# A change to a kernel

A Trainium2 kernel in Tile for eight cores. Each change is traced through the code before it is run; then its result is given, and at the end why.

## The inputs

From the reference program:

~~~python
D_MODEL = 1024
BATCH = 1
SEQ = 256
DEPTH = 2
GRID_W = 64
N_MIXERS = 2
NORM_EPS = 1e-6
ROPE_THETA = 10000.0
RET_HEADS = 4
RET_DK = 256
RET_DV = 512
RET_QK = RET_HEADS * RET_DK
RET_V = RET_HEADS * RET_DV
RET_CHUNK = 128
ATT_HEADS = 8
ATT_KV_HEADS = 2
ATT_HD = 128
ATT_GROUP = ATT_HEADS // ATT_KV_HEADS
ATT_Q = ATT_HEADS * ATT_HD
ATT_KV = ATT_KV_HEADS * ATT_HD
Q_BLOCK = 128
D_FF = 2816
N_EXPERTS = 8
TOP_K = 2
D_FF_EXPERT = 3584
kernel_name = 'hybrid_retention_gqa_moe_adaln_encoder'
_drawn_inputs = setup_float32
def setup_float32(seed: int = 0) -> dict:
    key = jax.random.key(0)
    ks = iter(jax.random.split(key, 40))
    D = D_MODEL
    def nrm(shape, scale):
        return jax.random.normal(next(ks), shape, jnp.float32) * scale
    def gain(n):
        return 1.0 + nrm((n,), 0.02)
    a = 5.0 + jnp.arange(RET_HEADS, dtype=jnp.float32)
    base_logit = jnp.log(2.0 ** a - 1.0)
    inp = {}
    inp['x'] = nrm((BATCH, SEQ, D), 1.0)
    inp['c'] = nrm((BATCH, D), 1.0)
    inp['l0_ada_w'] = nrm((D, 6 * D), 0.5 * D ** -0.5)
    inp['l0_ada_b'] = nrm((6 * D,), 0.01)
    inp['l0_norm1_g'] = gain(D)
    inp['l0_norm2_g'] = gain(D)
    inp['l0_ret_w_in'] = nrm((D, 2 * RET_QK + 2 * RET_V), D ** -0.5)
    inp['l0_ret_decay_logit'] = base_logit[None, :] + nrm((2, RET_HEADS), 0.01)
    inp['l0_ret_gn_g'] = gain(RET_V)
    inp['l0_ret_w_out'] = nrm((RET_V, D), RET_V ** -0.5)
    inp['l0_ffn_w_gate'] = nrm((D, D_FF), D ** -0.5)
    inp['l0_ffn_w_up'] = nrm((D, D_FF), D ** -0.5)
    inp['l0_ffn_w_down'] = nrm((D_FF, D), D_FF ** -0.5)
    inp['l1_ada_w'] = nrm((D, 6 * D), 0.5 * D ** -0.5)
    inp['l1_ada_b'] = nrm((6 * D,), 0.01)
    inp['l1_norm1_g'] = gain(D)
    inp['l1_norm2_g'] = gain(D)
    inp['l1_attn_w_qkv'] = nrm((D, ATT_Q + 2 * ATT_KV), D ** -0.5)
    inp['l1_attn_q_norm_g'] = gain(ATT_HD)
    inp['l1_attn_k_norm_g'] = gain(ATT_HD)
    inp['l1_attn_w_out'] = nrm((ATT_Q, D), ATT_Q ** -0.5)
    inp['l1_moe_w_router'] = nrm((D, N_EXPERTS), D ** -0.5)
    inp['l1_moe_b_router'] = nrm((N_EXPERTS,), 0.01)
    inp['l1_moe_w_gate'] = nrm((N_EXPERTS, D, D_FF_EXPERT), D ** -0.5)
    inp['l1_moe_w_up'] = nrm((N_EXPERTS, D, D_FF_EXPERT), D ** -0.5)
    inp['l1_moe_w_down'] = nrm((N_EXPERTS, D_FF_EXPERT, D), D_FF_EXPERT ** -0.5)
    inp['final_ada_w'] = nrm((D, 2 * D), 0.5 * D ** -0.5)
    inp['final_ada_b'] = nrm((2 * D,), 0.01)
    inp['final_norm_g'] = gain(D)
    return inp
def setup_float32(seed=0):
    import zlib
    import numpy as np
    out = dict(_drawn_inputs(seed))
    spreads = {}
    factors = {'l0_ada_b': 3.97,
     'l0_norm1_g': 5.802,
     'l0_norm2_g': 5.995,
     'l0_ret_gn_g': 6.686,
     'l1_ada_b': 4.733,
     'l1_norm1_g': 8.0,
     'l1_norm2_g': 18.632,
     'l1_attn_q_norm_g': 8.0,
     'l1_attn_k_norm_g': 8.0,
     'l1_moe_b_router': 29.209,
     'final_ada_b': 4.39,
     'final_norm_g': 7.756}
    for name, (base, spread) in spreads.items():
        noise = np.random.default_rng([zlib.crc32(name.encode()), seed]).standard_normal(out[name].shape)
        drawn = base * np.exp(spread * noise) if base else spread * noise
        out[name] = jnp.asarray(drawn.astype(out[name].dtype))
    for name, factor in factors.items():
        out[name] = (out[name] * factor).astype(out[name].dtype)
    return out
def setup_inputs():
    return {k: jnp.asarray(v).astype(jnp.bfloat16) for k, v in setup_float32(0).items()}
~~~

## The kernel

This version passes the check below. Parts that the changes do not touch are left out, as marked.

~~~python
import math
import ml_dtypes
import numpy as np
from concourse import bass, mybir
BF = mybir.dt.bfloat16
F32 = mybir.dt.float32
F16 = mybir.dt.float16
I32 = mybir.dt.int32
ACT = mybir.ActivationFunctionType
ALU = mybir.AluOpType
AX = mybir.AxisListType
ENG = mybir.EngineType
EPS = 1e-6
ALL8 = ("core_a", "core_b", "hbm")
QUAD = ("core_a", "core_b")
def input_shard_spec():
    return {
        "final_ada_w": (None, ALL8),
        "final_ada_b": (ALL8,),
        "l0_ret_gn_g": (ALL8,),
        "l0_ret_w_out": (ALL8, None),
        "l0_ffn_w_gate": (None, ALL8),
# ... lines 23 to 29 left out
def _tables():
    seq = 256
    row = np.repeat(np.arange(4, dtype=np.float32), 64)
    col = np.tile(np.arange(64, dtype=np.float32), 4)
    def axial(dim):
        half = dim // 2
        q = half // 2
        fr = 10000.0 ** (-np.arange(0, q, dtype=np.float32) * 2.0 / half)
        c, s = [], []
        for pos in (row, col):
            ang = pos[:, None] * fr[None, :]
            c += [np.cos(ang), np.cos(ang)]
            s += [-np.sin(ang), np.sin(ang)]
        return np.concatenate(c, 1), np.concatenate(s, 1)
    def tm(a):
        return a.reshape(2, 128, -1).transpose(1, 0, 2).reshape(128, -1)
# ... lines 46 to 50 left out
    ident = np.eye(128, dtype=np.float32)
# ... lines 52 to 55 left out
    iota = np.tile(np.arange(1, 257, dtype=np.float16)[None, :], (128, 1))
    bf = ml_dtypes.bfloat16
    return c0.astype(bf), c1.astype(np.float16), ca32, iota
def kernel(tc, ins, outs):
    nc = tc.nc
    out = outs[0]
    V, S, P, G, D = nc.vector, nc.scalar, nc.tensor, nc.gpsimd, nc.sync
# ... lines 63 to 67 left out
    SLOT = 14336
    NSLOT = 8
    with tc.sbuf_pool(name="main", bufs=1) as pool:
        cur = [0]
        def at(off, shape, dt, name):
            return pool.tile(shape, dt, name=name, tag=name, offset=off)
        def size(shape, dt):
            n = int(np.prod(shape[1:])) * {BF: 2, F16: 2, F32: 4, I32: 4}[dt]
            return (n + 31) // 32 * 32
        class Region:
            def __init__(self, lo, hi):
                self.lo = self.p = lo
                self.hi = hi
            def t(self, shape, dt, name):
                o = self.p
                self.p += size(shape, dt)
                assert self.p <= self.hi, (name, self.p, self.hi)
                return at(o, shape, dt, name)
            def sub(self, n):
                o = self.p
                self.p += n
                assert self.p <= self.hi, (self.p, self.hi)
                return Region(o, o + n)
        root = Region(0, 207 * 1024)
        per = root.sub(17664)
        rem = root.sub(34 * 1024)
        tmpA = root.sub(17920)
        wdnr = root.sub(6144)
        ring = root.sub(SLOT * 7)
        c0 = per.t([128, 256], BF, "c0")
        ident = c0[:, 0:128]
        tri = c0[:, 128:256]
        ident16 = per.t([128, 128], F16, "ident16")
        onesm = per.t([128, 128], BF, "onesm")
        ones1 = per.t([128, 128], BF, "ones1")
        iota = per.t([128, 256], F16, "iota")
        catab = per.t([128, 2, 2, 128], F16, "catab")
        mods0 = per.t([128, 4], F32, "mods0")
        mods1 = per.t([128, 6], F32, "mods1")
        own5 = per.t([128, 5], F32, "own5")
        pay0 = per.t([128, 2], F32, "pay0")
        pay0b = per.t([128, 4], F32, "pay0b")
        pay1 = per.t([128, 2], F32, "pay1")
        pay1b = per.t([128, 4], F32, "pay1b")
        payf = per.t([128, 10], F32, "payf")
        flat1 = per.t([128, 64], F32, "flat1")
        vrow = per.t([84, 128], BF, "vrow")
        vrow0 = per.t([56, 128], BF, "vrow0")
# ... lines 116 to 123 left out
        shb = per.t([128, 8, 2], BF, "shb")
        xsT = per.t([128, 256], F32, "xsT")
        x1T = per.t([128, 256], F32, "x1T")
        x2T = per.t([128, 256], F32, "x2T")
        shfB = per.t([128, 1024], F16, "shfB")
        brt = per.t([128, 8], F32, "brt")
        brow = per.t([128, 8], BF, "brow")
        wr = per.t([128, 8], BF, "wr")
        wrs = per.t([128, 8], F16, "wrs")
        sh3 = per.t([128, 1], BF, "sh3")
        grow = per.t([128, 4, 128], F32, "grow")
        r16 = per.t([128, 2], F32, "r16")
        x3t = per.t([128, 2, 128], F32, "x3t")
        bgu = per.t([128, 6], F32, "bgu")
        epsr = per.t([128, 1], F32, "epsr")
        l16 = per.t([128, 1], F32, "l16")
        wzero = per.t([128, 512], BF, "wzero")
        epsr5 = per.t([128, 1], F32, "epsr5")
        stz = per.t([128, 16], F32, "stz")
        m0AG = rem.t([128, 8, 2], F32, "m0AG")
        m0bAG = rem.t([128, 8, 4], F32, "m0bAG")
        m1AG = rem.t([128, 8, 2], F32, "m1AG")
        m1bAG = rem.t([128, 8, 4], F32, "m1bAG")
        mfAG = rem.t([128, 8, 10], F32, "mfAG")
        gnAG = rem.t([128, 8, 16], F32, "gnAG")
# ... lines 149 to 155 left out
        x3AG = rem.t([128, 8, 146], F32, "x3AG")
        rxM = [rem.t([128, 8, 128], BF, f"rxM{t}") for t in range(2)]
        uAG = [rem.t([128, 8, 66], F32, f"uAG{t}") for t in range(2)]
        slot = [Region(ring.lo + i * SLOT, ring.lo + (i + 1) * SLOT) for i in range(7)] + [Region(xx_lo, xx_lo + SLOT)]
        order = [2, 5, 6, 0, 3, 4, 1, 7]
        mid = Region(slot[3].lo, slot[4].hi)
        last = Region(slot[5].lo, slot[6].hi)
        shared = [m0AG, m0bAG, m1AG, m1bAG, mfAG, gnAG, z1AG, x1AG, f1AG, x2AG, oAG, x3AG] + rxM + uAG
        sp = D.partition_id()
        dvp = V.partition_id()
        gpp = G.partition_id()
        gate = [None]
        def load(out, in_, **kw):
            d = D.dma_start(out=out, in_=in_, **kw)
            if gate[0] is not None:
                tc.add_manual_dep(d.ins, gate[0].ins.name, mybir.DependencyInfo(mybir.DependencyClass.Sync, mybir.DependencyReason.DATA), reason="gate")
                gate[0] = None
        def act_table(n):
            S.add_instruction(mybir.InstLoadActFuncSet(name=nc.get_next_instruction_name(), act_func_set_id=n, ins=[], outs=[]))
# ... lines 175 to 192 left out
        wdn = at(wdnr.lo, [128, 3, 1024], BF, "wdn")
        def col(ap, lo, n):
            return ap[:, bass.ds(lo, n)].rearrange("(k p) c -> p k c", p=128)
        man = tc.manual_schedule(engines={ENG.SP, ENG.PE, ENG.DVE, ENG.Activation, ENG.Pool})
        man.__enter__()
        S.dma_start(out=xin[:, 1], in_=ins["x"][0, 128:256, :])
# ... lines 199 to 202 left out
        def vload(q, n):
            o, c = vlist[n]
            q.dma_start(out=vrow[o:o + c], in_=ins[n].rearrange("(i p) -> i p", p=128))
        for n in list(vlist)[:2]:
            vload(G, n)
        S.dma_start(out=c0[:], in_=c0_d[:, :])
# ... lines 209 to 214 left out
        def load_win(i, a=0, b=8):
            load(win[:, a:b, i * 256:(i + 1) * 256], col(ins["l0_ret_w_in"], wbase[i], 256)[:, a:b])
# ... lines 217 to 226 left out
        with tc.collective(replica_groups=[list(range(8))], shared_outs=[t[:] for t in shared], sems=len(shared)) as cc:
            sem_of = {id(t): cc.sems[i] for i, t in enumerate(shared)}
            def send(dst, src, **kw):
                s = sem_of[id(dst)]
                return s, cc.remote_dma_broadcast_einops(dst[:], src, remote_sem=s, **kw)
            def arrive(dst, token):
                cc.wait_inc(*token, acquire=[dst[:]])
            def gather(dst, src):
                s = sem_of[id(dst)]
                inc = cc.remote_dma_broadcast_einops(dst[:], src, remote_sem=s, repeat="R p f -> S p R f")
                cc.wait_inc(s, inc, acquire=[dst[:]])
            def alltoall(dst, src):
                s = sem_of[id(dst)]
                inc = cc.remote_dma_broadcast_einops(dst[:], src, remote_sem=s, rearrange="R p S f -> S p R f")
                cc.wait_inc(s, inc, acquire=[dst[:]])
            def rsq(dst, src, scale=None):
                S.activation(out=dst, in_=src, func=ACT.Ln, scale=1.0 if scale is None else scale, bias=epsr[0:dst.shape[0], :])
                S.activation(out=dst, in_=dst, func=ACT.Exp, scale=-0.5)
            def sigm(t):
                S.activation(out=t, in_=t, func=ACT.Exp, scale=-1.0)
                S.activation(out=t, in_=t, func=ACT.Ln, bias=1.0)
                S.activation(out=t, in_=t, func=ACT.Exp, scale=-1.0)
# ... lines 249 to 251 left out
            def plan_gu(e, c):
                todo.extend([(e, u, c, a, a + 4) for u in range(2) for a in (0, 4)])
# ... lines 254 to 260 left out
            def moe_load(n):
                for e, m, c, a, b in todo[:n]:
                    i = 3 * e + m
                    lo, hi = cuts[c] if m < 2 else (c * 512, c * 512 + 512)
                    rows = 8 if m < 2 else 7
                    if (e, m, c) not in wt:
                        wt[e, m, c] = at(slot[order[i % NSLOT]].lo + lo * rows * 2, [128, rows, hi - lo], BF, f"w{i}_{c}")
                    src = ins[("l1_moe_w_gate", "l1_moe_w_up", "l1_moe_w_down")[m]][e].rearrange("(k p) c -> p k c", p=128)
                    load(wt[e, m, c][:, a:b], src[:, a:b, lo:hi])
                del todo[:n]
            def w_gu(e, u, k, f):
                c = min(f // 2, 2)
                o = f * 128 - cuts[c][0]
                return wt[e, u, c][:, k, o:o + 128]
            with tc.psum_pool(name="psA", bufs=8) as ps, tc.sbuf_pool(name="small", bufs=2) as sm:
                def pt(shape, dt=F32, name="ps"):
                    return ps.tile(shape, dt, name=name, tag="ps")
                def warm(n):
                    pw_ = pt([128, 512], name="pwarm")
                    for _ in range(n):
                        P.matmul(pw_[:], lhsT=wzero[:, 0:128], rhs=wzero[:], start=True, stop=True)
                ssx = sm.tile([128, 2], F32, name="ssx")
                rsx = sm.tile([128, 2], F32, name="rsx")
# ... lines 284 to 294 left out
                def xpose(t):
                    for k in range(8):
                        P.transpose(pxt[k // 2][:, k % 2, t * 128:(t + 1) * 128], xh[:, t, k * 128:(k + 1) * 128], ident16[:])
                def matvec(dst, w, bias, n):
                    pm = pt([128, 8], name="pm")
                    for i in range(n):
                        for k in range(8):
                            P.matmul(pm[:, i:i + 1], lhsT=w[:, k, i * 128:(i + 1) * 128], rhs=cA[:, k:k + 1], start=k == 0, stop=k == 7)
                    return V.tensor_tensor(out=dst, in0=pm[:, 0:n], in1=bias, op=ALU.add)
# ... lines 304 to 335 left out
                DT = sm.tile([128, 512], F32, name="DT", bufs=1)
                DB = sm.tile([128, 512], F32, name="DB", bufs=1, tag="DB")
# ... lines 338 to 352 left out
                vsb = sm.tile([128, 2, 256], F16, name="vsb", tag="gt")
                def vmm(dst, c, t):
                    for k in range(8):
                        P.matmul(dst[:, t], lhsT=hT[:, k, t * 128:(t + 1) * 128], rhs=win[:, k, c:c + 256], start=k == 0, stop=k == 7)
                qkT = at(tmpA.lo, [128, 4, 256], F16, "qkT")
                qrs = []
                for t in range(2):
                    t1 = sm.tile([128, 2, 256], F16, name="t1", bufs=1, tag="t1")
                    t2 = sm.tile([128, 2, 256], F16, name="t2", bufs=1, tag="t2")
                    qr = sm.tile([128, 2, 256], F16, name="qr")
# ... lines 363 to 371 left out
                def qkxpose(t):
                    ptr = pt([128, 4, 128], F16, name="ptr")
                    for a in range(2):
                        for c in range(2):
                            P.transpose(ptr[:, a * 2 + c], qrs[t][:, a, c * 128:(c + 1) * 128], ident16[:])
                    S.copy(out=qkT[:, :, t * 128:(t + 1) * 128], in_=ptr[:])
                xg_ = at(tmpA.lo + 4096, [128, 2, 256], F32, "xg_")
                sg = sm.tile([128, 2, 256], F32, name="sg", bufs=1)
                def sig_gate(t):
                    V.tensor_scalar(out=xg_[:, t], in0=pg[:, t], scalar1=-80.0, scalar2=None, op0=ALU.max)
                    S.activation(out=sg[:, t], in_=xg_[:, t], func=ACT.Exp, scale=-1.0)
                    S.activation(out=sg[:, t], in_=sg[:, t], func=ACT.Ln, bias=1.0)
                    S.activation(out=sg[:, t], in_=sg[:, t], func=ACT.Exp, scale=-1.0)
# ... lines 385 to 392 left out
                sd = sm.tile([128, 2, 256], F16, name="sd", tag="ut")
# ... lines 394 to 423 left out
                gst = sm.tile([128, 2, 2, 6], F32, name="gst", bufs=1)
                mv = sm.tile([128, 2, 2], F32, name="mv", bufs=1)
                rgn = sm.tile([128, 2], F32, name="rgn", bufs=1)
                zt = sm.tile([128, 2, 256], F16, name="zt", tag="qk")
# ... lines 428 to 436 left out
                zT = [sm.tile([128, 256], F16, name=f"zT{c}", tag="av", bufs=3) for c in range(2)]
# ... lines 438 to 445 left out
                def spread(dst, pieces, buf):
                    k = 0
                    for i, p_ in enumerate(pieces):
                        n = p_.shape[1]
                        if i % 2:
                            last_ = V.tensor_copy(buf[:, k:k + n], p_[:])
                        else:
                            S.copy(out=buf[:, k:k + n], in_=p_[:])
                        k += n
                    alltoall(dst, buf[:])
                    gate[0] = last_
                groups = ((0, 1), (2, 3), (4, 5), (6,), (7,))
                def collect(src):
                    p_ = pt([128, 256], name="pc")
                    for r in range(8):
                        P.matmul(p_[:], lhsT=ident16[:], rhs=src[:, r], start=r == 0, stop=r == 7)
                    return p_
# ... lines 463 to 486 left out
                for k in range(8):
                    if k % 3 == 2:
                        S.activation(out=wgs[:, k], in_=wgu[:, k], func=ACT.Copy, scale=aa[:, 8 + k:9 + k])
                    else:
                        V.tensor_scalar(out=wgs[:, k], in0=wgu[:, k], scalar1=aa[:, 8 + k:9 + k], scalar2=None, op0=ALU.mult)
                def resid(dst, src, gate_, pm):
                    last_inst[0] = V.scalar_tensor_tensor(out=dst, in0=pm, scalar=gate_, in1=src, op0=ALU.mult, op1=ALU.add)
                last_inst = [None]
                pc = collect(z1AG)
                xb = sm.tile([128, 256], F16, name="xb")
# ... lines 497 to 511 left out
                warm(4)
                def squares(src, dst):
                    for a, b, on_act in ((0, 2, True), (3, 6, False), (2, 3, True), (6, 8, False)):
                        if on_act:
                            S.activation(out=dst[:, a:b], in_=src[:, a:b], func=ACT.Square)
                        else:
                            V.tensor_tensor(out=dst[:, a:b], in0=src[:, a:b], in1=src[:, a:b], op=ALU.mult)
                sq = at(tmpA.lo, [128, 8, 256], BF, "sq")
                squares(x1AG, sq)
                rb = sm.tile([128, 256], F32, name="rb", bufs=1)
# ... lines 522 to 536 left out
                for c, (a, b) in enumerate(fch):
                    w = b - a
                    gu = sm.tile([128, 2, 256], F32, name="gu", tag="gu")
                    eg = sm.tile([128, 256], F32, name="eg")
                    av = sm.tile([128, 256], F16, name="av", bufs=3)
# ... lines 542 to 555 left out
                pd = [pt([128, len(ks), 256], name="pd") for ks in groups]
                for c, (a, b) in enumerate(fch):
                    w = b - a
                    for ks, p_ in zip(groups, pd):
                        for k in ks:
                            P.matmul(p_[:, k - ks[0]], lhsT=wdn[0:w, c, k * 128:(k + 1) * 128], rhs=avs[c][0][0:w], start=c == 0 and k == ks[0], stop=c == 2 and k == ks[-1])
                pr2 = at(tmpA.lo + 4096, [128, 8, 256], F16, "pr2")
                spread(f1AG, pd, pr2)
                load(adaf[:], ins["final_ada_w"].rearrange("(p k) c -> p k c", k=8))
                moe_load(1)
                bq = sm.tile([128, 256], F32, name="bq", bufs=1, tag="sg")
# ... lines 567 to 572 left out
                bv = sm.tile([128, 1], F32, name="bv", bufs=1)
                matvec(pay1b[:], ada1b, vecT[:, bass.ds(dvp * 4 + 52, 4)], 4)
                gather(m1bAG, pay1b[:])
                S.copy(out=bq[:], in_=pbq[:])
                S.copy(out=bv[:], in_=pbv[:])
                act_table(6)
                gC = sm.tile([128, 2, 2, 128], F16, name="gC", bufs=1, tag="t1")
                gS = sm.tile([128, 2, 2, 128], F16, name="gS", bufs=1, tag="t2")
                def half(ap, r):
                    return ap.rearrange("p a (h r f) -> p a h r f", h=2, r=2)[:, :, :, r]
# ... lines 583 to 587 left out
                xb2 = sm.tile([128, 256], F16, name="xb")
# ... lines 589 to 592 left out
                load(iota[:], io_d[:, :])
                load(wr[:], ins["l1_moe_w_router"][bass.ds(sp * 128, 128), :])
                load(brow[:], ins["l1_moe_b_router"][:].partition_broadcast(128))
                moe_load(6)
                resid(x2T[:], x1T[:], mods0[:, 3:4], pc2[:])
                warm(4)
                V.tensor_copy(flat1[:, 16:48].rearrange("p (r i) -> p r i", i=4), m1bAG[:])
                V.scalar_tensor_tensor(out=aa[:, 24:32], in0=flat1[:, 32:40], scalar=1.0, in1=vecT[:, 16:24], op0=ALU.add, op1=ALU.mult)
                V.tensor_copy(mods1[:], flat1[:, 0:48].rearrange("p (j s) -> p j s", j=6)[:, :, bass.ds(dvp, 1)].rearrange("p j s -> p (j s)"))
                V.tensor_copy(own5[:, 0:4], aa[:, 0:32].rearrange("p (j s) -> p j s", j=4)[:, :, bass.ds(dvp, 1)].rearrange("p j s -> p (j s)"))
                V.tensor_copy(sh3[:], mods1[:, 3:4])
                prow = pt([128, 4, 128], name="prow")
                for i, c in enumerate((mods1[:, 5:6], own5[:, 3:4])):
                    dg = sm.tile([128, 128], F16, name="dg", bufs=4)
                    V.tensor_scalar(out=dg[:], in0=ident16[:], scalar1=c, scalar2=0.0625 if i == 1 else 1.0, op0=ALU.mult, op1=ALU.mult)
                    P.matmul(prow[:, i], lhsT=ones1[:], rhs=dg[:], start=True, stop=True)
                S.copy(out=grow[:, 1:3], in_=prow[:, 0:2])
                warm(3)
                isc = float(128 ** -0.5)
                sq2 = at(tmpA.lo, [128, 8, 256], BF, "sq2")
                squares(x2AG, sq2)
                pq = []
                pr_ = pt([128, 2], name="pr_")
                for t in range(2):
                    p_ = pt([128, 384], name="pq")
                    for k in range(8):
                        if t == 0 and k == 4:
                            for t_ in range(2):
                                for j in range(8):
# ... lines 622 to 624 left out
                r2 = sm.tile([128, 2], F32, name="r2", bufs=1)
                rsq(r2[:], pr_[:])
                qTk = sm.tile([128, 2, 256], F16, name="qTk", tag="qr")
                vt = sm.tile([128, 2, 128], F16, name="vt", bufs=1)
                rq = sm.tile([128, 2, 2], F32, name="rq", bufs=1)
                ssq = sm.tile([128, 2, 2], F32, name="ssq", bufs=1)
                qn = [sm.tile([128, 2, 128], F16, name="qn") for _ in range(2)]
                scq = sm.tile([128, 128], F32, name="scq", bufs=1)
                qks, us_ = [], []
                for t in range(2):
                    qk = sm.tile([128, 2, 128], F16, name="qk")
                    V.scalar_tensor_tensor(out=qk[:].rearrange("p a d -> p (a d)"), in0=pq[t][:, 0:256], scalar=r2[:, t:t + 1], in1=bq[:], op0=ALU.mult, op1=ALU.add)
                    qks.append(qk)
                    E = (V, G)[t]
                    u1 = sm.tile([128, 2, 128], F16, name="u1", tag="gt")
                    u2 = sm.tile([128, 2, 128], F16, name="u2", tag="ut")
# ... lines 641 to 644 left out
                pbr = pt([128, 8], name="pbr")
                P.matmul(pbr[:], lhsT=sh3[:].broadcast_to([128, 128]), rhs=wr[:], start=True, stop=True)
                pmf = pt([128, 8], name="pm")
                for i in range(2):
# ... lines 649 to 651 left out
                for t in range(2):
                    for a in (1, 0):
                        S.activation(out=scq[:], in_=qks[t][:, a], func=ACT.Square, accum_out=ssq[:, t, a:a + 1])
                    rsq(rq[:, t], ssq[:, t], 1.0 / 128.0)
                for t in range(2):
                    u1, u2 = us_[t]
                    V.tensor_tensor(out=u1[:, 1], in0=u1[:, 1], in1=u2[:, 1], op=ALU.add)
                    V.tensor_tensor(out=qn[t][:, 0], in0=u1[:, 0], in1=u2[:, 0], op=ALU.add)
                    V.tensor_scalar(out=qn[t][:, 1], in0=u1[:, 1], scalar1=rq[:, t, 1:2], scalar2=None, op0=ALU.mult)
# ... lines 661 to 671 left out
                rqs = sm.tile([128, 2], F32, name="rqs", bufs=1)
                V.tensor_scalar(out=rqs[:], in0=rq[:, :, 0], scalar1=isc, scalar2=None, op0=ALU.mult)
                pTs = sm.tile([128, 2, 256], F16, name="pTs", tag="qr")
                ppt = [pt([128, 256], F16, name="ppt") for _ in range(2)]
                mx = sm.tile([128, 2], F32, name="mx", bufs=1)
                sme = sm.tile([128, 2], F32, name="sme", bufs=1)
# ... lines 678 to 684 left out
                for it in range(2):
                    V.reduce_max(out=mx[:, it:it + 1], in_=pss_[it][:], axis=AX.X)
                    V.scalar_tensor_tensor(out=mx[:, it:it + 1], in0=mx[:, it:it + 1], scalar=-1.0, in1=rqs[:, it:it + 1], op0=ALU.mult, op1=ALU.mult)
                    pe_ = sm.tile([128, 256], F16, name="pe_", tag="gt")
# ... lines 689 to 692 left out
                for it in range(2):
                    V.reciprocal(out=sme[:, it:it + 1], in_=sme[:, it:it + 1])
                    pn = sm.tile([128, 256], F16, name="pn")
# ... lines 696 to 698 left out
                V.tensor_copy(pTs[:, 0], ppt[0][:])
                S.copy(out=pTs[:, 1], in_=ppt[1][:])
                pov = pt([128, 256], name="pov")
                for jt in range(2):
                    P.matmul(pov[:], lhsT=vt[:, jt], rhs=pTs[:, jt], start=jt == 0, stop=jt == 1)
                ob = sm.tile([128, 256], F16, name="ob", bufs=1)
                gate[0] = V.tensor_scalar(out=ob[:], in0=pov[:], scalar1=bv[:], scalar2=None, op0=ALU.add)
                gather(oAG, ob[:])
                warm(5)
                todo.insert(2, todo.pop(3))
                moe_load(3)
                V.tensor_copy(flat1[:, 48:64].rearrange("p (r i) -> p r i", i=2), mfAG[:, :, 0:2])
                V.reduce_sum(out=brt[:], in_=mfAG[:, :, 2:10].rearrange("p r c -> p c r"), axis=AX.X)
                V.tensor_tensor(out=brt[:], in0=brt[:], in1=brow[:], op=ALU.add)
                V.scalar_tensor_tensor(out=aa[:, 32:40], in0=flat1[:, 56:64], scalar=1.0, in1=vecT[:, 24:32], op0=ALU.add, op1=ALU.mult)
                V.tensor_copy(own5[:, 4:5], aa[:, bass.ds(dvp + 32, 1)])
                prf = pt([128, 128], name="prf")
                dgf = sm.tile([128, 128], F16, name="dg", bufs=4)
                V.tensor_scalar(out=dgf[:], in0=ident16[:], scalar1=own5[:, 4:5], scalar2=0.0625, op0=ALU.mult, op1=ALU.mult)
                P.matmul(prf[:], lhsT=ones1[:], rhs=dgf[:], start=True, stop=True)
                S.copy(out=grow[:, 3], in_=prf[:])
                for h2 in range(2):
                    psf = pt([128, 512], name="psf")
                    for k4 in range(4):
                        k = h2 * 4 + k4
                        dg = sm.tile([128, 128], F16, name="dg", bufs=4)
                        V.tensor_scalar(out=dg[:], in0=ident16[:], scalar1=flat1[:, 48 + k:49 + k], scalar2=None, op0=ALU.mult)
                        P.matmul(psf[:, k4 * 128:(k4 + 1) * 128], lhsT=ones1[:], rhs=dg[:], start=True, stop=True)
                    S.copy(out=shfB[:, h2 * 512:(h2 + 1) * 512], in_=psf[:])
                x3p = sm.tile([128, 146], F32, name="x3p", bufs=1)
                pw = pt([128, 256], name="pw")
                for r in range(8):
                    P.matmul(pw[:], lhsT=wo1[:, r], rhs=oAG[:, r], start=r == 0, stop=r == 7)
                xb3 = sm.tile([128, 256], F16, name="xb")
                resid(xb3[:], x2T[:], mods1[:, 2:3], pw[:])
                sq3 = at(tmpA.lo + 10752, [128, 256], BF, "sq3")
                S.activation(out=sq3[:], in_=xb3[:], func=ACT.Square, scale=1.0 / 32.0)
                pwt = pt([128, 2, 128], F16, name="pwt")
                for t in range(2):
                    P.transpose(pwt[:, t], xb3[:, t * 128:(t + 1) * 128], ident16[:])
                plg = pt([128, 2, 9], name="plg")
                for t in range(2):
                    P.matmul(plg[:, t, 0:8], lhsT=xb3[:, t * 128:(t + 1) * 128], rhs=wrs[:], start=True, stop=True)
                for t in range(2):
                    P.matmul(plg[:, t, 8:9], lhsT=sq3[:, t * 128:(t + 1) * 128], rhs=ones1[:, 0:1], start=True, stop=True)
                V.tensor_tensor(out=x3p[:, 0:128].bitcast(F16).rearrange("p (t d) -> p t d", t=2), in0=pwt[:], in1=grow[:, 2:3].broadcast_to([128, 2, 128]), op=ALU.mult)
                gate[0] = V.tensor_copy(x3p[:, 128:146], plg[:].rearrange("p t e -> p (t e)"))
                gather(x3AG, x3p[:])
                V.tensor_copy(x3t[:], pwt[:])
            tmpB = Region(tmpA.lo, tmpA.hi)
            PT = [tmpB.t([128, 2, 256], BF, f"PT{e}") for e in range(4)]
            Q = tmpB.t([128, 4, 2, 256], F16, "Q")
            moo = tmpB.t([128, 2, 8, 128], BF, "moo")
            ys3 = tmpB.t([128, 2, 1024], BF, "ys3")
            us = [at(wdnr.lo + 2048 * t, [128, 1024], F16, f"us{t}") for t in range(2)]
            moe_load(len(todo))
            with tc.psum_pool(name="psB", bufs=1) as pp, tc.sbuf_pool(name="moe", bufs=2) as ms:
                wa = [pp.tile([128, 512], F32, name=f"wa{i}") for i in range(4)]
                wb = [pp.tile([128, 512], F32, name=f"wb{i}") for i in range(4)]
                for t in wb[::-1] + wa:
                    P.matmul(t[:], lhsT=wzero[:, 0:128], rhs=wzero[:], start=True, stop=True)
                def small(shape, name, dt=F32):
                    return ms.tile(shape, dt, name=name, bufs=1)
                own = bass.ds((gpp % 2) * 4, 4)
                Lo = small([128, 2, 4], "Lo")
                red = small([128, 18], "red")
                V.reduce_sum(out=red[:], in_=x3AG[:, :, 128:146].rearrange("p r c -> p c r"), axis=AX.X)
                r3 = small([128, 2], "r3")
                rsq(r3[:], red[:].rearrange("p (t e) -> p t e", t=2)[:, :, 8])
                L = small([128, 2, 8], "L")
                m8 = small([128, 2, 8], "m8")
                mk = small([128, 2, 2, 4], "mk")
                mb = small([128, 2, 4], "mb", BF)
                for t in range(2):
                    V.scalar_tensor_tensor(out=L[:, t], in0=red[:, t * 9:t * 9 + 8], scalar=r3[:, t:t + 1], in1=brt[:], op0=ALU.mult, op1=ALU.add)
                G.tensor_copy(Lo[:], L[:, :, own])
                for t in range(2):
                    V.max(out=m8[:, t], in_=L[:, t])
                for t in range(2):
                    V.tensor_scalar(out=mb[:, t], in0=Lo[:, t], scalar1=m8[:, t, 1:2], scalar2=None, op0=ALU.is_ge)
                ppos = wb[3][:, 0:16].rearrange("p (a b) -> p a b", a=4)
                P.matmul(ppos[:, 2], lhsT=ones1[:], rhs=mb[:, 1], start=True, stop=False)
                P.matmul(ppos[:, 2], lhsT=ones1[:], rhs=mb[:, 0], start=False, stop=True)
                P.matmul(ppos[:, 0], lhsT=tri, rhs=mb[:, 0], start=True, stop=True)
                P.matmul(ppos[:, 1], lhsT=tri, rhs=mb[:, 1], start=True, stop=False)
                P.matmul(ppos[:, 1], lhsT=ones1[:], rhs=mb[:, 0], start=False, stop=True)
                V.tensor_scalar(out=r16[:], in0=r3[:], scalar1=16.0, scalar2=None, op0=ALU.mult)
                cnt = small([1, 2, 4], "cnt", I32)
                cf = small([1, 4], "cf")
                V.tensor_scalar(out=cnt[:, 0], in0=ppos[0:1, 2], scalar1=1.0, scalar2=256.0, op0=ALU.max, op1=ALU.min)
                pos1 = small([128, 2, 4], "pos1")
                V.scalar_tensor_tensor(out=pos1[:], in0=ppos[:, 0:2], scalar=1.0, in1=mb[:], op0=ALU.add, op1=ALU.mult)
                def one_hot(e):
                    for t in range(2):
                        V.tensor_scalar(out=PT[e][:, t], in0=iota[:], scalar1=pos1[:, t, e:e + 1], scalar2=r16[:, t:t + 1], op0=ALU.is_equal, op1=ALU.mult)
                one_hot(0)
                V.tensor_scalar(out=cf[:], in0=ppos[0:1, 2], scalar1=128.5, scalar2=511.0, op0=ALU.is_gt, op1=ALU.mult)
                V.tensor_scalar(out=cnt[:, 1], in0=cf[:], scalar1=1.0, scalar2=None, op0=ALU.add)
                sr = [P.shape_register(2 * e) for e in range(4)]
                sr2 = [P.shape_register(2 * e + 1) for e in range(4)]
                def extent(reg, b, e):
                    v = nc.values_load(cnt[0:1, b, e:e + 1], engines=(ENG.PE,), min_val=1, max_val=(256, 512)[b], skip_runtime_bounds_check_because="cnt is clamped to 1..256 (row 0) and is 1 or 512 (row 1) by construction")
                    P.move_shape([reg], [[(1, v)]])
                extent(sr[0], 0, 0)
                def dispatch(e, xe, g, w):
                    for k in (2 * g, 2 * g + 1):
                        o = w[:, (k % 2) * 256:(k % 2) * 256 + 256]
                        for t in range(2):
                            P.matmul(o.shape_from_register(sr[e]), lhsT=x3AG[:, k, t * 64:(t + 1) * 64].bitcast(F16), rhs=PT[e][:, t].shape_from_register(sr[e]), start=t == 0, stop=t == 1)
                    for k in (2 * g, 2 * g + 1):
                        o, i_ = xe[:, k], w[:, (k % 2) * 256:(k % 2) * 256 + 256]
                        if g % 2:
                            V.tensor_scalar(out=o, in0=i_, scalar1=flat1[:, 24 + k:25 + k], scalar2=None, op0=ALU.add)
                        else:
                            S.activation(out=o, in_=i_, func=ACT.Identity, bias=flat1[:, 24 + k:25 + k])
                xe = ms.tile([128, 8, 256], BF, name="xe")
                for g in range(4):
                    dispatch(0, xe, g, wb[g])
                df = small([128, 2], "df")
                pw2 = small([128, 2, 2], "pw2")
                V.tensor_tensor(out=df[:], in0=m8[:, :, 0], in1=m8[:, :, 1], op=ALU.subtract)
                S.activation(out=df[:], in_=df[:], func=ACT.Exp, scale=-1.0)
                act_table(18)
                V.tensor_scalar(out=df[:], in0=df[:], scalar1=1.0, scalar2=None, op0=ALU.add)
                V.reciprocal(out=pw2[:, :, 0], in_=df[:])
                V.tensor_scalar(out=pw2[:, :, 1], in0=pw2[:, :, 0], scalar1=-1.0, scalar2=1.0, op0=ALU.mult, op1=ALU.add)
                wc = small([128, 2, 4], "wc")
                for t in range(2):
                    V.tensor_scalar(out=mk[:, t, 0], in0=Lo[:, t], scalar1=m8[:, t, 0:1], scalar2=pw2[:, t, 0:1], op0=ALU.is_equal, op1=ALU.mult)
                    V.tensor_scalar(out=mk[:, t, 1], in0=Lo[:, t], scalar1=m8[:, t, 1:2], scalar2=pw2[:, t, 1:2], op0=ALU.is_equal, op1=ALU.mult)
                V.tensor_tensor(out=wc[:], in0=mk[:, :, 0], in1=mk[:, :, 1], op=ALU.add)
                ys = []
                def down_mm(e, ae, b, h, o, lo, n):
                    for f in range(7):
                        oo, rr = o, wt[e, 2, h][:, f, lo:lo + n]
                        if b:
                            oo, rr = o.shape_from_register(sr2[e]), rr.shape_from_register(sr2[e])
                        P.matmul(oo, lhsT=ae[:, f, b * 128:(b + 1) * 128], rhs=rr, start=f == 0, stop=f == 6)
                def down(e, ae):
                    y = ms.tile([128, 2, 1024], BF, name=f"ys{e}", bufs=1)
                    ys.append(y)
                    for b in (1, 0):
                        for h in range(2):
                            down_mm(e, ae, b, h, wb[2 * b + h][:], 0, 512)
                        S.copy(out=y[:, b, 0:512], in_=wb[2 * b][:])
                        V.tensor_copy(y[:, b, 512:1024], wb[2 * b + 1][:])
                def down_last(ae):
                    y = ys3
                    ys.append(y)
                    down_mm(3, ae, 1, 0, wb[3][:], 0, 512)
                    S.copy(out=y[:, 1, 0:512], in_=wb[3][:])
                    down_mm(3, ae, 0, 0, wb[0][:], 0, 512)
                    V.tensor_copy(y[:, 0, 0:512], wb[0][:])
                    def tail_mm(fs):
                        for f in fs:
                            for q in range(2):
                                P.matmul(wb[1 + q][:, 0:256], lhsT=ae[:, f, 0:128], rhs=wt[3, 2, 1][:, f, q * 256:q * 256 + 256], start=f == 0, stop=f == 6)
                    tail_mm(range(4))
                    down_mm(3, ae, 1, 1, wb[3][:], 0, 512)
                    S.copy(out=y[:, 1, 512:1024], in_=wb[3][:])
                    tail_mm(range(4, 7))
                    V.tensor_copy(y[:, 0, 768:1024], wb[2][:, 0:256])
                    S.copy(out=y[:, 0, 512:768], in_=wb[1][:, 0:256])
                def combine(e, b, h, ts=(0, 1)):
                    for t in ts:
                        o = wa[t * 2 + h][:]
                        rr = ys[e][:, b, h * 512:(h + 1) * 512]
                        if b:
                            o, rr = o.shape_from_register(sr2[e]), rr.shape_from_register(sr2[e])
                        P.matmul(o, lhsT=Q[:, e, b, t * 128:(t + 1) * 128], rhs=rr, start=e == 0 and b == 0, stop=e == 3 and b == 0)
                prev = None
                for e in range(4):
                    ae = ms.tile([128, 7, 256], BF, name="ae")
                    xn = ms.tile([128, 8, 256], BF, name="xe") if e < 3 else None
                    PW = ms.tile([128, 2, 256], F16, name="PW", bufs=1)
                    for f in range(7):
                        w = wb[f % 4] if e == 3 and f > 1 else wa[f % 4]
                        for u in range(2):
                            for k in range(8):
                                P.matmul(w[:, u * 256:u * 256 + 256].shape_from_register(sr[e]), lhsT=w_gu(e, u, k, f), rhs=xe[:, k].shape_from_register(sr[e]), start=k == 0, stop=k == 7)
                        sgm = ms.tile([128, 256], F32, name="sgm")
                        S.activation(out=sgm[:], in_=w[:, 0:256], func=ACT.Silu)
                        V.tensor_tensor(out=ae[:, f], in0=w[:, 256:512], in1=sgm[:], op=ALU.mult)
                        if f == 0 and e < 3:
                            one_hot(e + 1)
                            extent(sr[e + 1], 0, e + 1)
# ... lines 885 to 891 left out
                        if f == 6:
                            pq_ = wb[3][:].bitcast(F16)[:, 0:512].rearrange("p (b c) -> p b c", b=2)
                            for b in range(2):
                                for t in range(2):
                                    P.transpose(pq_[:, b, t * 128:(t + 1) * 128], PW[:, t, b * 128:(b + 1) * 128], ident16[:])
                            S.copy(out=Q[:, e], in_=pq_)
                        if e == 3 and f in (2, 3, 6):
                            c = {2: 0, 3: 1, 6: 2}[f]
                            for h in (1, 0):
                                for b in range(2):
                                    combine(c, b, h)
                        if 2 <= f <= 5 and e < 3:
                            dispatch(e + 1, xn, f - 2, wb[(2, 3, 0, 1)[f - 2]])
                    prev = ae
                    xe = xn
                down_last(prev)
                rtok, utok = [], []
                for h in range(2):
                    for b in (1, 0):
                        combine(3, b, h, (0, 1) if h == 0 else (0,))
                for b in (1, 0):
                    combine(3, b, 1, (1,))
                def evac(t, h):
                    i_ = wa[t * 2 + h][:].rearrange("p (s d) -> p s d", s=4)
                    if h == t:
                        V.tensor_copy(moo[:, t, h * 4:h * 4 + 4], i_)
                    else:
                        S.copy(out=moo[:, t, h * 4:h * 4 + 4], in_=i_)
                for t in range(2):
                    for h in range(2):
                        evac(t, h)
                    rtok.append(send(rxM[t], moo[:, t], rearrange="R p S f -> S p R f"))
                act_table(6)
                for _ in range(6):
                    P.matmul(wb[2][:], lhsT=wzero[:, 0:128], rhs=wzero[:], start=True, stop=True)
                x4 = small([128, 2, 128], "x4")
                payu = [small([128, 66], f"payu{t}") for t in range(2)]
                sq4 = small([128, 128], "sq4")
                for t in range(2):
                    V.memset(payu[t][:, 65:66], 0.0)
                for t in range(2):
                    arrive(rxM[t], rtok[t])
                    psm = wb[t][:, 0:128]
                    for r in range(8):
                        P.matmul(psm, lhsT=ident, rhs=rxM[t][:, r], start=r == 0, stop=r == 7)
                    V.tensor_tensor(out=x4[:, t], in0=psm, in1=grow[:, 1], op=ALU.mult)
                    V.tensor_tensor(out=x4[:, t], in0=x4[:, t], in1=x3t[:, t], op=ALU.add)
                    S.activation(out=sq4[:], in_=x4[:, t], func=ACT.Square, scale=1.0 / 512.0, accum_out=payu[t][:, 64:65])
                    V.tensor_tensor(out=payu[t][:, 0:64].bitcast(F16), in0=x4[:, t], in1=grow[:, 3], op=ALU.mult)
                    utok.append(send(uAG[t], payu[t][:], repeat="R p f -> S p R f"))
                ss5 = small([128, 2], "ss5")
                r5 = small([128, 2], "r5")
                ofin = ms.tile([128, 2, 1024], BF, name="ofin", tag="xe")
                def cols(ap, a, b):
                    return ap[:, a * 128:b * 128].rearrange("p (r d) -> p r d", d=128)
                def scale5(t):
                    arrive(uAG[t], utok[t])
                    V.reduce_sum(out=ss5[:, t:t + 1], in_=uAG[t][:, :, 64:65].rearrange("p r t -> p t r"), axis=AX.X)
                    S.activation(out=r5[:, t:t + 1], in_=ss5[:, t:t + 1], func=ACT.Ln, bias=epsr5[:])
                    S.activation(out=r5[:, t:t + 1], in_=r5[:, t:t + 1], func=ACT.Exp, scale=-0.5)
                def scaled(t, h, on_act):
                    o, i_ = cols(us[t], 4 * h, 4 * h + 4), uAG[t][:, 4 * h:4 * h + 4, 0:64].bitcast(F16)
                    if on_act:
                        S.activation(out=o, in_=i_, func=ACT.Copy, scale=r5[:, t:t + 1])
                    else:
                        V.tensor_scalar(out=o, in0=i_, scalar1=r5[:, t:t + 1], scalar2=None, op0=ALU.mult)
                def store(q, t, h):
                    q.dma_start(out=out[0, t * 128:(t + 1) * 128, h * 512:h * 512 + 512], in_=ofin[:, t, h * 512:h * 512 + 512])
                def shift(E, t, h):
                    E.tensor_tensor(out=ofin[:, t, h * 512:h * 512 + 512], in0=us[t][:, h * 512:h * 512 + 512], in1=shfB[:, h * 512:h * 512 + 512], op=ALU.add)
                scale5(0)
                scaled(0, 1, False)
                shift(G, 0, 1)
                scaled(0, 0, False)
                scale5(1)
                shift(V, 0, 0)
                store(D, 0, 0)
                scaled(1, 1, True)
                scaled(1, 0, False)
                shift(V, 1, 0)
                store(D, 1, 0)
# ... lines 973 to 977 left out
~~~

## The check

Each version is built for the chip and then run in the instruction-level simulator with its race detector on. The run must end, and the outputs must be finite and agree with the reference within bounds. A version can fail by a data race, a semaphore race, a deadlock, NaN or inf, wrong values, a read of memory that it has not written, or a refusal by the build. The simulator fills memory that was never written with NaN and refuses most reads of bytes that still belong to an earlier tile. Tile gives a tile its slot at its first write; tiles of one tag take their slots in the order in which the code first writes them, while other ready work may be reordered; a deadlock over slots is found when the kernel is built. The race detector takes semaphore waits and drains, with what follows from them, as order. Queue order serves between TensorE's matmuls and transposes, except in the row-tile case below; on another engine it does not order a compute instruction's write after an earlier compute instruction's read, whatever the distance. It also counts as data races, when nothing orders them, two engines on one PSUM bank and 32-partition quadrant, reads included; two matmuls from different row tiles of one tiling mode into one bank and quadrant; and two Pool instructions in which different Q7 cores both read or both write the same 16 partitions, the cores being counted from each operand's start partition. A wait on an engine's compute instruction covers its earlier compute instructions. Most reads of SBUF or PSUM bytes last written under another tensor's name are refused, padding included.

## Change 1, to the kernel above

~~~diff
--- before.py
+++ after.py
@@ -133,7 +133,7 @@
         sh3 = per.t([128, 1], BF, "sh3")
         grow = per.t([128, 4, 128], F32, "grow")
         r16 = per.t([128, 2], F32, "r16")
-        x3t = per.t([128, 2, 128], F32, "x3t")
+        x3t = per.t([128, 2, 128], F16, "x3t")
         bgu = per.t([128, 6], F32, "bgu")
         epsr = per.t([128, 1], F32, "epsr")
         l16 = per.t([128, 1], F32, "l16")
@@ -602,11 +602,11 @@
                 V.tensor_copy(own5[:, 0:4], aa[:, 0:32].rearrange("p (j s) -> p j s", j=4)[:, :, bass.ds(dvp, 1)].rearrange("p j s -> p (j s)"))
                 V.tensor_copy(sh3[:], mods1[:, 3:4])
                 prow = pt([128, 4, 128], name="prow")
-                for i, c in enumerate((mods1[:, 5:6], own5[:, 3:4])):
+                for i, c in enumerate((own5[:, 3:4],)):
                     dg = sm.tile([128, 128], F16, name="dg", bufs=4)
-                    V.tensor_scalar(out=dg[:], in0=ident16[:], scalar1=c, scalar2=0.0625 if i == 1 else 1.0, op0=ALU.mult, op1=ALU.mult)
+                    V.tensor_scalar(out=dg[:], in0=ident16[:], scalar1=c, scalar2=0.0625, op0=ALU.mult, op1=ALU.mult)
                     P.matmul(prow[:, i], lhsT=ones1[:], rhs=dg[:], start=True, stop=True)
-                S.copy(out=grow[:, 1:3], in_=prow[:, 0:2])
+                S.copy(out=grow[:, 2], in_=prow[:, 0])
                 warm(3)
                 isc = float(128 ** -0.5)
                 sq2 = at(tmpA.lo, [128, 8, 256], BF, "sq2")
@@ -745,6 +745,15 @@
                 gate[0] = V.tensor_copy(x3p[:, 128:146], plg[:].rearrange("p t e -> p (t e)"))
                 gather(x3AG, x3p[:])
                 V.tensor_copy(x3t[:], pwt[:])
+                gB = at(wdnr.lo + 4096, [128, 1024], F16, "gB")
+                for h2 in range(2):
+                    pgb = pt([128, 512], name="pgb")
+                    for k4 in range(4):
+                        k = 40 + h2 * 4 + k4
+                        dg = sm.tile([128, 128], F16, name="dg", bufs=4)
+                        V.tensor_scalar(out=dg[:], in0=ident16[:], scalar1=flat1[:, k:k + 1], scalar2=None, op0=ALU.mult)
+                        P.matmul(pgb[:, k4 * 128:(k4 + 1) * 128], lhsT=ones1[:], rhs=dg[:], start=True, stop=True)
+                    S.copy(out=gB[:, h2 * 512:(h2 + 1) * 512], in_=pgb[:])
             tmpB = Region(tmpA.lo, tmpA.hi)
             PT = [tmpB.t([128, 2, 256], BF, f"PT{e}") for e in range(4)]
             Q = tmpB.t([128, 4, 2, 256], F16, "Q")
@@ -807,7 +816,7 @@
                             P.matmul(o.shape_from_register(sr[e]), lhsT=x3AG[:, k, t * 64:(t + 1) * 64].bitcast(F16), rhs=PT[e][:, t].shape_from_register(sr[e]), start=t == 0, stop=t == 1)
                     for k in (2 * g, 2 * g + 1):
                         o, i_ = xe[:, k], w[:, (k % 2) * 256:(k % 2) * 256 + 256]
-                        if g % 2:
+                        if g == 1 or (g == 3 and e == 0):
                             V.tensor_scalar(out=o, in0=i_, scalar1=flat1[:, 24 + k:25 + k], scalar2=None, op0=ALU.add)
                         else:
                             S.activation(out=o, in_=i_, func=ACT.Identity, bias=flat1[:, 24 + k:25 + k])
@@ -834,31 +843,33 @@
                         if b:
                             oo, rr = o.shape_from_register(sr2[e]), rr.shape_from_register(sr2[e])
                         P.matmul(oo, lhsT=ae[:, f, b * 128:(b + 1) * 128], rhs=rr, start=f == 0, stop=f == 6)
+                def gated(y, b, lo, n, src):
+                    V.tensor_tensor(out=y[:, b, lo:lo + n], in0=src, in1=gB[:, lo:lo + n], op=ALU.mult)
                 def down(e, ae):
                     y = ms.tile([128, 2, 1024], BF, name=f"ys{e}", bufs=1)
                     ys.append(y)
                     for b in (1, 0):
                         for h in range(2):
                             down_mm(e, ae, b, h, wb[2 * b + h][:], 0, 512)
-                        S.copy(out=y[:, b, 0:512], in_=wb[2 * b][:])
-                        V.tensor_copy(y[:, b, 512:1024], wb[2 * b + 1][:])
+                        gated(y, b, 0, 512, wb[2 * b][:])
+                        gated(y, b, 512, 512, wb[2 * b + 1][:])
                 def down_last(ae):
                     y = ys3
                     ys.append(y)
                     down_mm(3, ae, 1, 0, wb[3][:], 0, 512)
-                    S.copy(out=y[:, 1, 0:512], in_=wb[3][:])
+                    gated(y, 1, 0, 512, wb[3][:])
                     down_mm(3, ae, 0, 0, wb[0][:], 0, 512)
-                    V.tensor_copy(y[:, 0, 0:512], wb[0][:])
+                    gated(y, 0, 0, 512, wb[0][:])
                     def tail_mm(fs):
                         for f in fs:
                             for q in range(2):
                                 P.matmul(wb[1 + q][:, 0:256], lhsT=ae[:, f, 0:128], rhs=wt[3, 2, 1][:, f, q * 256:q * 256 + 256], start=f == 0, stop=f == 6)
                     tail_mm(range(4))
                     down_mm(3, ae, 1, 1, wb[3][:], 0, 512)
-                    S.copy(out=y[:, 1, 512:1024], in_=wb[3][:])
+                    gated(y, 1, 512, 512, wb[3][:])
                     tail_mm(range(4, 7))
-                    V.tensor_copy(y[:, 0, 768:1024], wb[2][:, 0:256])
-                    S.copy(out=y[:, 0, 512:768], in_=wb[1][:, 0:256])
+                    gated(y, 0, 512, 256, wb[1][:, 0:256])
+                    gated(y, 0, 768, 256, wb[2][:, 0:256])
                 def combine(e, b, h, ts=(0, 1)):
                     for t in ts:
                         o = wa[t * 2 + h][:]
@@ -924,20 +935,20 @@
                 act_table(6)
                 for _ in range(6):
                     P.matmul(wb[2][:], lhsT=wzero[:, 0:128], rhs=wzero[:], start=True, stop=True)
-                x4 = small([128, 2, 128], "x4")
                 payu = [small([128, 66], f"payu{t}") for t in range(2)]
                 sq4 = small([128, 128], "sq4")
                 for t in range(2):
                     V.memset(payu[t][:, 65:66], 0.0)
+                psms = [wb[t][:, 0:128] for t in range(2)]
+                for t in range(2):
+                    P.matmul(psms[t], lhsT=ident16[:], rhs=x3t[:, t], start=True, stop=False)
                 for t in range(2):
                     arrive(rxM[t], rtok[t])
-                    psm = wb[t][:, 0:128]
+                    psm = psms[t]
                     for r in range(8):
-                        P.matmul(psm, lhsT=ident, rhs=rxM[t][:, r], start=r == 0, stop=r == 7)
-                    V.tensor_tensor(out=x4[:, t], in0=psm, in1=grow[:, 1], op=ALU.mult)
-                    V.tensor_tensor(out=x4[:, t], in0=x4[:, t], in1=x3t[:, t], op=ALU.add)
-                    S.activation(out=sq4[:], in_=x4[:, t], func=ACT.Square, scale=1.0 / 512.0, accum_out=payu[t][:, 64:65])
-                    V.tensor_tensor(out=payu[t][:, 0:64].bitcast(F16), in0=x4[:, t], in1=grow[:, 3], op=ALU.mult)
+                        P.matmul(psm, lhsT=ident, rhs=rxM[t][:, r], start=False, stop=r == 7)
+                    V.tensor_tensor(out=payu[t][:, 0:64].bitcast(F16), in0=psm, in1=grow[:, 3], op=ALU.mult)
+                    V.scalar_tensor_tensor(out=sq4[:], in0=psm, scalar=2.0 ** -18, in1=psm, op0=ALU.mult, op1=ALU.mult, accum_out=payu[t][:, 64:65])
                     utok.append(send(uAG[t], payu[t][:], repeat="R p f -> S p R f"))
                 ss5 = small([128, 2], "ss5")
                 r5 = small([128, 2], "r5")
~~~

### Trace

1. Hunks in the diff's order.
 - `x3t` changes from F32 to F16 (512 bytes fewer in `per`).
 - The `prow` loop keeps only `own5[:, 3:4]`; `S.copy` writes `grow[:, 2]` alone.
 - A new tile `gB` at `wdnr.lo + 4096`, [128, 1024] F16; two `pgb` tiles of tag `ps`; eight `dg` tiles.
 - `dispatch`: the choice of VectorE or ScalarE for evacuation.
 - `down` and `down_last`: copies become `gated`, VectorE multiplies by `gB`; banks `wb[0..3]`.
 - Final part: `x4` goes, `psms` start from `ident16` times `x3t` in `wb[0]` and `wb[1]`; the payload and the sum of squares read `psm` directly.

2. `x3t`. The writer is `V.tensor_copy(x3t[:], pwt[:])`, from `pwt`, an F16 PSUM tile that holds the transposes of the F16 `xb3`. An F16 destination loses nothing. Its old reader, the add into `x4`, is removed; the new one is `P.matmul(psms[t], lhsT=ident16[:], rhs=x3t[:, t], ...)`, both operands F16, [128, 128] each. This closes.

3. `prow`. With one entry, i = 0, `prow[:, 0]` receives the `own5[:, 3:4]` diagonal scaled by 0.0625, which the old code gave to i = 1. The copy `out=grow[:, 2], in_=prow[:, 0]` is [128, 128] on both sides. `grow[:, 2:3]` is read for `x3p` and gets the same values as before. Does a reader of `grow[:, 1]` remain? The only printed one was the `x4` multiply, and it is removed. `grow[:, 3]` is written from `prf`, which did not change.

4. `gB` space. `wdnr` is 6144 bytes. `us[0]` takes 0 to 2048, `us[1]` 2048 to 4096, `gB` 4096 to 6144. The end meets the end of `wdnr` exactly, and `us` and `gB` do not overlap. `wdn` used the same bytes; its readers are the `pd` matmuls, whose results go through `spread(f1AG, ...)` and a gather long before `gB`. The first write of `gB` is under its own name by `S.copy`, covering columns 0 to 511 and then 512 to 1023, so no byte is unwritten at the first `gated`.

5. Are the `gB` values the right gate? `flat1[:, 16:48]` holds `m1bAG`, and `mods1` views `flat1[:, 0:48]` as six groups of eight, so `mods1[:, 5]` is taken from columns 40 to 47. The new loop has `k = 40 + h2 * 4 + k4`: first trip 40, h2 = 1 with k4 = 0 gives 44, last 47. `ones1` times the diagonal puts chunk k − 40 across all partitions at columns (k − 40)·128, the same scheme as `shfB`. So `gB` is the gate by model column, and `ys` has model columns along its free dimension. The gate therefore multiplies in the expert output instead of after the sum; it does not depend on the token, so the algebra holds.

6. Tags in that block. `dg` has four buffers, each one written by VectorE and read by one matmul that follows directly; the eight new uses rotate without any held tile. The two `pgb` tiles take one bank each of the eight in tag `ps` and end with their `S.copy`. An earlier `ps` tile has its last reader above, `pwt` included, since `x3t` is copied before `gB`. No slot cycle appears.

7. `dispatch`. For e = 0: g = 1 and 3 go to VectorE, as before. For e > 0, g = 3 moves to ScalarE with `ACT.Identity` and the same bias column `24 + k`. Both forms add the same shift from PSUM into `xe`. This changes load balance only.

8. `gated`. Each is one PSUM input `src`, one SBUF input `gB`, and a BF output in SBUF: legal. Trip b = 1 reads `wb[2]` and `wb[3]`, trip b = 0 reads `wb[0]` and `wb[1]`, with lo 0 and 512 matching `gB`. In `down_last`, `wb[1][:, 0:256]` is columns 512 to 767 (q = 0) and `wb[2]` is 768 to 1023, which agrees with `tail_mm`. Columns not reached by the register shape hold finite data, since the warm loop wrote every `wb` bank whole.

9. `psms`. `wb[0]` and `wb[1]` are separate banks, so each `start=True` clears only its own bits. For t = 0 the group is `ident16` times `x3t[:, 0]` (start), then eight `ident` times `rxM[0][:, r]` with start False, stop at r = 7. The Trainium skill's PSUM page says a matmul without the first flag adds where the bit is set; the first matmul set it for all 128 columns. The warm matmuls use `wb[2]`, another bank. Does `wb[0]` still have a pending reader? Its `gated` read feeds the `combine` of e = 3, which precedes these matmuls, and Tile tracks the overlap. The sum is x3 + gated experts, which is the old `x4`.

10. Payload. `V.tensor_tensor(out=payu..., in0=psm, in1=grow[:, 3])` has one PSUM and one SBUF input: legal. Next is `V.scalar_tensor_tensor(out=sq4[:], in0=psm, scalar=2.0 ** -18, in1=psm, op0=ALU.mult, op1=ALU.mult, accum_out=payu[t][:, 64:65])`. The constant is right, since (1/512)² is 2^-18. Where do the inputs lie? Both `in0` and `in1` are `psm`, which is `wb[t][:, 0:128]`, a PSUM tile; the scalar is an immediate.

11. Is that operand pair allowed? The PSUM page of the Trainium skill states that a VectorE instruction may take at most one tensor input from PSUM, and that given two, trn2 reads the second as zeros and reports no error. The exceptions named there, pointer scalars and the match-value pairs, do not cover this. The old code avoided the pair by squaring `x4` from SBUF on ScalarE.

12. Following the consequence: with the second input zero, `sq4` is 0 and `payu[t][:, 64:65]` is 0 on every core, for both t. In `scale5`, `ss5` sums eight zeros, then `r5` is exp(−0.5·ln(0 + `epsr5`)). `epsr5` is filled in an unprinted line; as a positive epsilon it gives a finite but far too large factor, the same for all tokens. `scaled` multiplies every output by it. That is wrong. A refusal by the builder over the same operand pair is the other way this could show; the printed lines do not decide that.

13. Remaining: `sq4` is written by VectorE only and read by nobody. `payu[t][:, 65:66]` is still zeroed, and the send follows both writers. `sq4` reuse between t = 0 and t = 1 is write after write on one tile, which Tile tracks. Nothing else here fails.

14. Weighing. Layout, gate columns, space, banks and accumulation hold. One fault stands: the square with both tensor inputs in PSUM, certain on every schedule. As the hardware rule is stated, the sum of squares becomes zero and the final normalisation is wrong; a refusal for that operand pair ranks second. The forecast is wrong values.

Verdict before the run: it gives wrong values (chance of passing: 17 in 100).

### Result

The version was refused by the build.

~~~text
AssertionError: scalar_tensor_tensor: in0 and in1 cannot both be in PSUM; an instruction reads at most one non-scalar input from PSUM (copy one to SBUF first)
~~~

## Trying a fix

Steps 10 and 11 name this fault: the message's in0 and in1 are both `psm`, a slice of `wb[t]`, in the call that writes `sq4`. A repair needs a square with at most one PSUM tensor input; ScalarE's `Square` of `psm` has that and restores neither `x4` nor a copy.

~~~diff
--- before.py
+++ after.py
@@ -949,5 +949,5 @@
                         P.matmul(psm, lhsT=ident, rhs=rxM[t][:, r], start=False, stop=r == 7)
                     V.tensor_tensor(out=payu[t][:, 0:64].bitcast(F16), in0=psm, in1=grow[:, 3], op=ALU.mult)
-                    V.scalar_tensor_tensor(out=sq4[:], in0=psm, scalar=2.0 ** -18, in1=psm, op0=ALU.mult, op1=ALU.mult, accum_out=payu[t][:, 64:65])
+                    S.activation(out=sq4[:], in_=psm, func=ACT.Square, scale=1.0 / 512.0, accum_out=payu[t][:, 64:65])
                     utok.append(send(uAG[t], payu[t][:], repeat="R p f -> S p R f"))
                 ss5 = small([128, 2], "ss5")
~~~

The activation takes `psm` once and its scale of 1/512 gives the same 2^-18, so the refusal goes. ScalarE and VectorE now both read bank `wb[t]`; Tile orders two engines on one bank, and the send waits for both writers of `payu[t]`. No bytes are added. A fault hidden by the early refusal, in the sharing of `wdnr` or in the seeded sums, is the remaining risk and looks small; a pass is expected. Chance of passing: 86 in 100.

The patched version passed the check.

The pass confirms that the build's refusal came from the operand pair alone, and that no later fault failed the check; the patched version was not run on a chip. The patch cures the fault, with one PSUM input where there were two. It gives up a part of the change: the square goes back to ScalarE, so two engines read each `psm` and Tile orders the reads. `gB`, `gated` and the seeded sums stay.

## Why change 1 failed

The rule that decides the case is a limit of one PSUM tensor input for each VectorE instruction. It stands in the builder's message and in the Trainium skill's page on PSUM; that both operands are the same bytes makes no difference. Before the change, ScalarE squared `x4[:, t]`, an SBUF tile and the only tensor input.

On a chip. The build refuses this version, so no program exists and nothing reaches a chip.

The trace in hindsight. Steps 10 and 11 reached the right line and the right rule. Step 12 went wrong: it carried the instruction on into a run, "`sq4` is 0", and left the refusal as something "the printed lines do not decide". Step 14 then ranked the refusal second. Both steps took it as likelier, with nothing printed to support it, that the build lets through an operand pair barred for VectorE.

Two printed facts spoke for a refusal. Both operand spaces are known when the kernel is built, because each `wb[t]` is a tile of `psB`. The check's own text names "a refusal by the build" as a way to fail, and a refusal, where there is one, comes before any value is computed. The page's silent zeros describe what an instruction does once it executes, which does not show that the builder emits it.

The patched version keeps `gB`, `gated` and `psms`, and its pass agrees with what the trace found of them.

To carry over. When a change makes a VectorE instruction read a matmul result directly, look up the pool of each tensor input. Two from PSUM in one `scalar_tensor_tensor`, even the same slice, should be forecast as a build refusal. The limit holds for other VectorE instructions too, and a pointer scalar does not count towards it.
